# A change to a kernel

A Trainium2 kernel in Tile. Each change is traced through the code before it is run; then its result is given, and at the end why.

## The inputs

From the reference program:

~~~python
D_MODEL = 1024
BATCH = 1
SEQ = 1024
DEPTH = 1
CHUNK = 64
N_MEM = 256
GDN_HEAD_DIM = 128
GDN_WIDTH = D_MODEL
GDN_HEADS = GDN_WIDTH // GDN_HEAD_DIM
CONV_WIDTH = 4
GLA_HEADS = 4
GLA_KEY_WIDTH = D_MODEL // 2
GLA_VAL_WIDTH = D_MODEL
GLA_KEY_DIM = GLA_KEY_WIDTH // GLA_HEADS
GLA_VAL_DIM = GLA_VAL_WIDTH // GLA_HEADS
GLA_GATE_RANK = 16
GLA_GATE_TAU = 16.0
XATTN_HEADS = 4
XATTN_HEAD_DIM = D_MODEL // XATTN_HEADS
D_FF = 4 * D_MODEL
NORM_EPS = 1e-6
IN_SIZES = (GDN_WIDTH, GDN_WIDTH, GDN_WIDTH, GDN_WIDTH, GDN_HEADS, GDN_HEADS,
            GLA_KEY_WIDTH, GLA_KEY_WIDTH, GLA_VAL_WIDTH, GLA_VAL_WIDTH, GLA_GATE_RANK,
            D_MODEL, D_MODEL)
IN_WIDTH = 4 * GDN_WIDTH + 2 * GDN_HEADS + 2 * GLA_KEY_WIDTH + 2 * GLA_VAL_WIDTH + GLA_GATE_RANK + 2 * D_MODEL
kernel_name = "hybrid_gdn_gla_gated_merge_xattn_sqrelu"
_drawn_inputs = setup_inputs
def setup_inputs(seed: int = 0) -> dict:
    key = jax.random.key(seed)
    ks = iter(jax.random.split(key, 32))
    nrm = lambda shape, scale: jax.random.normal(next(ks), shape, jnp.float32) * scale
    gain = lambda n: 1.0 + nrm((DEPTH, n), 0.02)
    a_log = jnp.log(jax.random.uniform(next(ks), (DEPTH, GDN_HEADS), jnp.float32, 1.0, 16.0))
    dt = jnp.exp(jax.random.uniform(next(ks), (DEPTH, GDN_HEADS), jnp.float32, np.log(1e-3), np.log(1e-1)))
    dt_bias = dt + jnp.log(-jnp.expm1(-dt))
    return {
        "x": nrm((BATCH, SEQ, D_MODEL), 1.0),
        "mem": nrm((BATCH, N_MEM, D_MODEL), 1.0),
        "norm_mix_g": gain(D_MODEL),
        "w_in": nrm((DEPTH, D_MODEL, IN_WIDTH), D_MODEL ** -0.5),
        "gdn_conv_w": nrm((DEPTH, CONV_WIDTH, 3 * GDN_WIDTH), CONV_WIDTH ** -0.5),
        "gdn_a_log": a_log,
        "gdn_dt_bias": dt_bias,
        "gdn_norm_g": gain(GDN_HEAD_DIM),
        "gla_w_gate2": nrm((DEPTH, GLA_GATE_RANK, GLA_KEY_WIDTH), GLA_GATE_RANK ** -0.5),
        "gla_b_gate": nrm((DEPTH, GLA_KEY_WIDTH), 0.1),
        "gla_norm_g": gain(GLA_VAL_DIM),
        "w_branch_gdn": nrm((DEPTH, GDN_WIDTH, D_MODEL), GDN_WIDTH ** -0.5),
        "w_branch_gla": nrm((DEPTH, GLA_VAL_WIDTH, D_MODEL), GLA_VAL_WIDTH ** -0.5),
        "w_out": nrm((DEPTH, D_MODEL, D_MODEL), D_MODEL ** -0.5),
        "norm_xattn_g": gain(D_MODEL),
        "norm_mem_g": gain(D_MODEL),
        "xattn_wq": nrm((DEPTH, D_MODEL, D_MODEL), D_MODEL ** -0.5),
        "xattn_wk": nrm((DEPTH, D_MODEL, D_MODEL), D_MODEL ** -0.5),
        "xattn_wv": nrm((DEPTH, D_MODEL, D_MODEL), D_MODEL ** -0.5),
        "xattn_wo": nrm((DEPTH, D_MODEL, D_MODEL), D_MODEL ** -0.5),
        "norm_mlp_g": gain(D_MODEL),
        "mlp_w1": nrm((DEPTH, D_MODEL, D_FF), D_MODEL ** -0.5),
        "mlp_w2": nrm((DEPTH, D_FF, D_MODEL), D_FF ** -0.5),
        "norm_final_g": 1.0 + nrm((D_MODEL,), 0.02),
    }
def setup_inputs(seed=0):
    import zlib
    import numpy as np
    out = dict(_drawn_inputs(seed))
    spreads = {}
    factors = {'norm_mix_g': 3.325,
     'gdn_norm_g': 8.0,
     'gla_b_gate': 3.995,
     'gla_norm_g': 8.0,
     'norm_xattn_g': 8.0,
     'norm_mem_g': 8.0,
     'norm_mlp_g': 14.066,
     'norm_final_g': 8.426}
    for name, (base, spread) in spreads.items():
        noise = np.random.default_rng([zlib.crc32(name.encode()), seed]).standard_normal(out[name].shape)
        drawn = base * np.exp(spread * noise) if base else spread * noise
        out[name] = __import__('jax').numpy.asarray(drawn.astype(out[name].dtype))
    for name, factor in factors.items():
        out[name] = (out[name] * factor).astype(out[name].dtype)
    return out
~~~

## The kernel

This version passes the check below. Parts that the changes do not touch are left out, as marked.

~~~python
import heapq
from collections import deque
from contextlib import ExitStack
import numpy as np
import concourse.bass as bass
import concourse.tile as tile
from concourse import mybir
from concourse.masks import make_identity
F32 = mybir.dt.float32
F32R = mybir.dt.float32r
AF = mybir.ActivationFunctionType
ALU = mybir.AluOpType
AX = mybir.AxisListType
MUL, ADD, SUB = ALU.mult, ALU.add, ALU.subtract
P = 128
D = 1024
T = 1024
NB = 8
MEM = 256
GH = 8
LH = 4
XH = 4
EPS = 1e-6
HALF = 512
NEG = -1.0e30
NFILL = 4
GF = (8, 32, 18, 24, 24, 16, 8)
RAWS = 4
DK = 15
LA, FLU = 3, 84
RING = 4
SC0, FL, V0 = 36, 14, 400
DIRP, FW = (6,), 5
EXB, THB, GLOV, TE = 7, 1, (0, 2, 4, 6), 1
FA, FB, FC, FD, FE, FG, FH, FI = 18, 24, 30, 20, 48, 24, 3, 0
SE = ((0, 0, 0, 0, 0, 0, 0, 0), (0, 1, 0, 1, 1, 1, 0, 1), (0, 1, 0, 1, 0, 1, 0, 0))
FF = ((24, 24), (24, 24))
LR = 5
LOVU = (5,)
LOV = (0, 2, 5)
GLG, GN, GE = 1, (0, 1, 1, 2), 1
ZA = "z"
DH = ((0, 1, 2, 3), (4, 5, 6, 7), (), ())
XF = (4, 12, 10, 8)
SF, PF0, PUF = 11, 4, 3
QLOV = (0, 2, 5)
def c3(t):
    return t.rearrange("p (c t) -> p c t", t=P)
def bcol(t, n):
    return t.rearrange("p (c t) -> p c t", t=1).broadcast_to([P, t.shape[1], n])
OPCODES = ("Matmult", "Activation", "TensorTensor", "TensorScalarPtr", "DMACopy", "Memset", "TensorCopy", "TensorReduce",
           "Reciprocal", "StreamTranspose", "TensorScalarAffineSelect")
ENGINES = {mybir.EngineType.PE: "tensor", mybir.EngineType.DVE: "vector", mybir.EngineType.Activation: "scalar",
           mybir.EngineType.Pool: "gpsimd", mybir.EngineType.SP: "sync"}
ROUNDS, TOP, PAD = 4, 228656, 128
HOLD = 20000
WAITS, MARGIN = {"vector": 150}, 20000
def size(ap):
    n = 1
    for _, w in ap.ap[1:]:
        n *= w
    return n
class Op:
    dma = port = False
    bytes = own = 0
    def __init__(self, ins, flex):
        eng = self.eng = ENGINES[ins.engine]
        ins_, outs = [[x for x in q if getattr(x, "bass_ap", None) is not None] for q in (ins.ins, ins.outs)]
        n = size(outs[0])
        psum = lambda x: x.bass_ap.tensor.name[:3] in ("pd_", "ps_")
        self.name, self.opcode, self.acc = ins.name, ins.opcode, []
        for w, q in enumerate((ins_, outs)):
            for x in q:
                if x.bass_ap.tensor.name[:4] == "out_":
                    continue
                lo = hi = x.bass_ap.offset
                for st, k in x.ap[1:]:
                    hi += st * (k - 1)
                p = x.ap[0][0]
                if p > 1:
                    lo, hi = lo % p, hi - lo + lo % p
                if psum(x):
                    lo, hi = 0, HALF
                self.acc.append((x.bass_ap.tensor.name, lo, hi, w))
        sums = ins.opcode == "TensorTensor"
        two = sum(size(x) > 1 and not psum(x) for x in ins_) > 1
        self.flex = flex and sums and two and n > 16
        wide = max([n] + [size(x) for x in ins_])
        cols = sum(size(x) == 1 for x in ins_) if n > 1 else 0
        step = lambda x: size(x) > 1 and x.ap[-1][0] not in (0, 1) or len(x.ap) > 2 and x.ap[-1][1] * x.ap[-2][1] > 1 and x.ap[-2][0] == 1
        rough = any(step(x) for x in ins_ + outs)
        scan = getattr(ins, "is_tensor_tensor_scan", False)
        vec = 65 + wide * 1.042 + 58 * min(cols, 1)
        if scan:
            vec = 65 + wide * 2.08
        elif ins.opcode == "StreamTranspose":
            vec = (830 if rough else 90) + wide * 1.042
        elif ins.opcode == "Reciprocal" or n <= 16 and wide <= 16:
            vec = 82
        pool = {"Memset": 20 + n * 0.875, "TensorScalarAffineSelect": 140 + n * 0.89, "TensorCopy": 140 + n * 0.9}
        self.costs = costs = {"vector": vec, "gpsimd": 245 + n * 1.98 if sums else pool.get(ins.opcode, 100 + n)}
        if sums and n <= 16:
            costs["gpsimd"] = 330 + 160 * n
        if ins.opcode == "DMACopy":
            self.dma, self.cost, self.lat = True, 60, 2600
            self.bytes = n * 4 * outs[0].ap[0][1]
        elif eng == "tensor":
            m = size(ins_[0])
            if ins.is_transpose:
                self.cost = m * 0.85
            elif ins_[0].dtype == F32R:
                self.cost = m * 0.4427 + (4 if m < HALF else 0)
            else:
                self.cost = max(m, size(ins_[1])) * 1.667 + 8
            self.lat = 205
        elif eng == "scalar":
            self.cost = (60 if psum(ins_[0]) else 95) + n * (1.71 if rough else 0.834) + 90 * min(cols, 1) + 90 * (len(outs) > 1)
            self.lat, self.own = 140, 130
        else:
            self.port = eng == "gpsimd" or two
            self.place(eng)
    def place(self, eng):
        self.eng, self.cost = eng, self.costs[eng]
        self.lat, self.own = {"vector": (125, 115), "gpsimd": (120, 120)}[eng]
class Mark:
    eng, port, dma, flex, acc, cost, lat, own, opcode = "mark", False, False, False, (), 0, 0, 0, ""
    def __init__(self, pool, at):
        self.pool, self.at = pool, at
class Plan:
    def __init__(self, tc):
        self.tc, self.marks, self.calls = tc, [], []
        self.ops, self.pools, self.tiles, self.top = [], {}, {}, {"left": [], "right": [], "psum": []}
    def trace(self):
        return self.tc.nc.cur_bb.bb.instructions
    def pool(self, pool, side, bufs):
        below = self.top[side] = [p for p in self.top[side] if p["open"]]
        self.pools[id(pool)] = q = {"side": side, "below": list(below), "tags": {}, "open": True, "bufs": bufs, "pool": pool,
                                    "marks": [m for m in self.marks if (m.pool["side"] == "psum") == (side == "psum")]}
        below.append(q)
        return q
    def close(self, q):
        q["open"] = False
        self.marks.append(Mark(q, len(self.trace())))
    def extent(self, q):
        w = lambda p: sum(n * k for n, k in p["tags"].values())
        base, n = sum(w(b) for b in q["below"]), w(q)
        return (TOP - base - n, TOP - base) if q["side"] == "right" else (base, base + n)
    def tile(self, pool, tag, bufs, name, nbytes):
        q = self.pools[id(pool)]
        n, k = q["tags"].get(tag, (0, 0))
        q["tags"][tag] = max(n, nbytes), max(k, bufs or q["bufs"])
        self.tiles[name] = q, tag, nbytes
    def place(self, name):
        q, tag, nbytes = self.tiles[name]
        lo = self.extent(q)[0]
        for t, (n, k) in q["tags"].items():
            if t == tag:
                return lo, lo + n * k
            lo += n * k
    def depend(self):
        ops = self.ops
        at = {id(o): i for i, o in enumerate(ops)}
        ends, room = {}, {}
        of = {id(q): k for k, q in self.pools.items()}
        for k, q in self.pools.items():
            a, b = self.extent(q)
            over = [m for m in q["marks"] if self.extent(m.pool)[0] < b + PAD and a < self.extent(m.pool)[1] + PAD]
            ends[k] = [at[id(m)] for m in over]
            room[k] = [of[id(m.pool)] for m in over]
        end = {}
        for i, o in enumerate(ops):
            for t, *_ in o.acc:
                if t in self.tiles:
                    end[t] = i
        old_of, holds, prev, newest = {}, {}, {}, {}
        for t in dict.fromkeys(t for o in ops for t, *_ in o.acc if t in self.tiles):
            q, tag, _ = self.tiles[t]
            k = of[id(q)], tag
            h = holds.setdefault(k, [])
            prev[t] = newest.get(k)
            newest[k] = t
            if len(h) >= q["tags"][tag][1]:
                old_of[t] = min(h, key=end.get)
                h.remove(old_of[t])
            h.append(t)
        uses, tiles_of = {t: set() for t in self.tiles}, {k: [] for k in of.values()}
        live, base, roots = {}, {}, {}
        deps, later, first = [], [[] for _ in ops], [set() for _ in ops]
        for i, o in enumerate(ops):
            d = set()
            if o.eng == "mark":
                for t in tiles_of[of[id(o.pool)]]:
                    first[i].update(uses[t])
            for t, lo, hi, w in o.acc:
                if t not in live:
                    live[t], base[t] = [], []
                    if t in self.tiles:
                        k = of[id(self.tiles[t][0])]
                        if t in old_of:
                            base[t] = [uses[old_of[t]]]
                        else:
                            a, b = self.place(t)
                            for r in room[k]:
                                for old in tiles_of[r]:
                                    x, y = self.place(old)
                                    if x < b + PAD and a < y + PAD:
                                        base[t].append(uses[old])
                        tiles_of[k].append(t)
                if t in self.tiles:
                    first[i].update(ends[of[id(self.tiles[t][0])]])
                    uses[t].add(i)
                ps = t[:3] in ("pd_", "ps_")
                old = {j for j, l, h, wj in live[t] if (w or wj or ps) and l <= hi and lo <= h and j != i}
                d |= old
                if not old:
                    later[i] += base[t]
                if t in self.tiles and not old:
                    if prev[t]:
                        first[i].add(roots[prev[t]])
                    roots.setdefault(t, i)
                if w:
                    live[t] = [x for x in live[t] if not (lo <= x[1] and x[2] <= hi) or x[0] == i]
                live[t].append((i, lo, hi, w))
            deps.append(d)
        for i, d in enumerate(deps):
            d.update(*later[i])
            d.discard(i)
            first[i].discard(i)
        self.first = first
        return deps
    def latest(self, deps, at, end):
        ops, n = self.ops, len(self.ops)
        last = [end] * n
        users, order = [0] * n, []
        for d in deps:
            for j in d:
                users[j] += 1
        todo = [i for i in range(n) if not users[i]]
        while todo:
            i = todo.pop()
            o = ops[i]
            s = last[i] = at[i] if o.eng == "tensor" else last[i] - o.cost
            for j in deps[i]:
                q = ops[j]
                if q.eng != "tensor":
# ... lines 246 to 252 left out
        users, after = [[] for _ in range(n)], [[] for _ in range(n)]
# ... lines 254 to 266 left out
        def arrive(i):
            if ops[i].eng == "mark":
                start[i] = ready[i]
                return done(after[i], ready[i], ops[i], 0)
            if ops[i].dma:
                ready[i] = max(ready[i], prio[i] - HOLD)
            heapq.heappush(wait_q["flex" if ops[i].flex else ops[i].eng], (ready[i], i))
            heapq.heappush(events, ready[i])
        def done(us, e, o, lat, own=0):
            for u in us:
                ready[u] = max(ready[u], e + (own if o.eng == ops[u].eng and not o.dma else lat))
                left[u] -= 1
                if not left[u]:
                    arrive(u)
# ... lines 281 to 367 left out
    def apply(self, made):
        ins = [i for i in self.trace() if i.engine in ENGINES and i.opcode in OPCODES]
        assert [i.opcode for i in ins] == made[2]
        for q in made[0]:
            for i, j in zip(q, q[1:]):
                self.tc.add_manual_dep(ins[j], ins[i].name, mybir.DependencyInfo(
                    mybir.DependencyClass.NoSync, mybir.DependencyReason.DATA))
class Either:
    def __init__(self, nc, plan, made, name):
        self.nc, self.plan, self.made, self.name = nc, plan, made, name
    def __getattr__(self, op):
        name = self.name
        if op == "tensor_tensor":
            k = len(self.plan.calls)
            self.plan.calls.append(len(self.plan.trace()))
            name = self.made and self.made[1][k] or name
        return getattr(getattr(self.nc, name), op)
class Chip:
    def __init__(self, nc, plan, made):
        self.sync, self.scalar, self.tensor = nc.sync, nc.scalar, nc.tensor
        self.vector, self.gpsimd = (Either(nc, plan, made, e) for e in ("vector", "gpsimd"))
class Planned(Exception):
    pass
class Layer:
    def __init__(self, ctx, tc, a, made):
        self.ctx, self.tc, self.a, self.plan, self.made = ctx, tc, a, Plan(tc), made
        self.nc = Chip(tc.nc, self.plan, made)
        self.n = 0
        self.dense = deque()
    def name(self, s):
        self.n += 1
        return f"{s}_{self.n}"
    def pool(self, ctx, name, side, bufs=1):
        p = ctx.enter_context(self.tc.tile_pool(name=name, bufs=bufs, side=side, reuse_waits="tile"))
        ctx.callback(self.plan.close, self.plan.pool(p, side, bufs))
        return p
    def pad(self, pool, nbytes, *first):
        for shape, tag, bufs in first:
            self.til(pool, shape, tag, F32R if tag == "wop" else F32, bufs)
        self.nc.gpsimd.memset(self.til(pool, [P, nbytes // 4], "pad", bufs=1)[:, 0:1], 0.0)
    def til(self, pool, shape, tag, dt=F32, bufs=None):
        return self.made_in(pool, shape, dt, tag, self.name(tag), bufs)
    def made_in(self, pool, shape, dt, tag, name, bufs):
        kw = {} if bufs is None else {"bufs": bufs}
        t = pool.tile(list(shape), dt, tag=tag, name=name, **kw)
        self.plan.tile(pool, tag, bufs, (t if isinstance(t, bass.AP) else t[:]).tensor.name, 4 * int(np.prod(shape[1:])))
        return t
    def psd(self):
        return self.made_in(self.ps, [P, HALF], F32, "d", self.name("pd"), 4)
    def pss(self):
        return self.made_in(self.ps, [P, HALF], F32, "s", self.name("ps"), 4)
    def load(self, dst, src):
        self.nc.sync.dma_start(dst, src)
    def push(self, name, gen):
        self.dense.append((name, gen))
    def fill(self, n):
        while n > 0 and self.dense:
            try:
                next(self.dense[0][1])
                n -= 1
            except StopIteration:
                self.dense.popleft()
    def until(self, name):
        while any(k == name for k, _ in self.dense):
            try:
                next(self.dense[0][1])
            except StopIteration:
                self.dense.popleft()
    def drain(self):
        while self.dense:
            self.fill(1)
    CHAIN = (0, 1, 0, 0, 4, 0, 4)
    def bank(self, banks, unit, p, new):
        k = unit, self.CHAIN[p]
        if p == k[1]:
            banks[k] = new()
        return banks[k], p == k[1]
    def mm3(self, out, pairs, first=True, last=True, more=False):
        nc = self.nc
        n = len(pairs)
        for i, ((lh, ll), (rh, rl)) in enumerate(pairs):
            nc.tensor.matmul(out, lh, rh, start=first and i == 0, stop=False, skip_group_check=more)
            yield
            nc.tensor.matmul(out, lh, rl, start=False, stop=False, skip_group_check=more)
            yield
            nc.tensor.matmul(out, ll, rh, start=False, stop=last and i == n - 1, skip_group_check=more)
            yield
    def all3(self, out, pairs):
        for _ in self.mm3(out, pairs):
            pass
    def hk(self, k, half):
        t = self.hb[k % 2, half]
        return t[:, 0, k // 2], t[:, 1, k // 2]
    def g_fm(self, getw, evict):
        w = getw()
        yield
        for half in range(2):
            pt = self.psd()
            yield from self.mm3(pt, [((w[0][:, k], w[1][:, k]), self.hk(k, half)) for k in range(NB)])
            evict(half, pt)
    def rsqrt(self, pool, v, n):
        nc = self.nc
        y = self.til(pool, [P, 8], "rs_y", bufs=2)[:, :n]
        t = self.til(pool, [P, 8], "rs_t", bufs=2)[:, :n]
        o = self.til(pool, [P, 8], "rs_o", bufs=3)[:, :n]
        nc.gpsimd.tensor_tensor(y, v, self.mhalf[:, :n], ALU.pow)
        nc.vector.tensor_tensor(t, y, y, MUL)
        nc.vector.tensor_tensor(t, t, v, MUL)
        nc.vector.tensor_scalar(t, t, -0.5, 1.5, MUL, ADD)
        nc.vector.tensor_tensor(o, y, t, MUL)
        return o
    def split(self, raw, hi, lo, lo_eng=None):
        nc = self.nc
        nc.scalar.activation(hi, raw, AF.Copy)
        (lo_eng or nc.gpsimd).tensor_tensor(lo, raw, hi.bitcast(F32), SUB)
    def wunit(self, wp, src, lo_eng=None):
        hi = self.til(wp, [P, NB, P], "whi", F32R, bufs=2)
        lo = self.til(wp, [P, NB, P], "wlo", F32R, bufs=2)
        for i in range(2):
            s = slice(4 * i, 4 * i + 4)
            raw = self.til(wp, [P, 4, P], "raw", bufs=2)
            self.load(raw, src[:, s])
            self.split(raw, hi[:, s], lo[:, s], lo_eng)
        return hi, lo
# ... lines 492 to 504 left out
    def transpose4(self, srcs):
        pt = self.pss()
        for i, s in enumerate(srcs):
            self.nc.tensor.transpose(pt[:, i * P:(i + 1) * P], s, self.ident)
        return pt
    def slot(self, name, shape=(NB, HALF), dt=F32R):
        pool = self.bp if name[0] == "A" else self.bp2
        return self.til(pool, (P,) + shape, name, dt, bufs=1)
    def colsum(self, out, src, n):
        for i in range(n):
            self.nc.tensor.matmul(out[:, i:i + 1], src[:, i * P:(i + 1) * P], self.ones, start=True, stop=True)
    def rms_cols(self, pool, acc, n, scale=1.0 / D):
        pt = self.pss()
        self.colsum(pt, acc, n)
        v = self.til(pool, [P, 16], "n_v", bufs=2)[:, :n]
        self.nc.vector.tensor_scalar(v, pt[:, :n], scale, EPS, MUL, ADD)
        return self.rsqrt(pool, v, n)
    def rows_of(self, r, n):
        pt = self.pss()
        for i in range(n):
            self.nc.tensor.matmul(pt[:, i * P:(i + 1) * P], r[:, i:i + 1].broadcast_to([P, P]), self.ident,
                                  start=True, stop=True)
        return pt
    def sumsq_add(self, pool, acc, blk, src, eng, tag, bufs):
        nc = self.nc
        if blk == 0:
            nc.scalar.activation(acc, src, AF.Square)
            return
        q = self.til(pool, [P, HALF], tag, bufs=bufs)[:, :src.shape[1]]
        nc.scalar.activation(q, src, AF.Square)
        eng.tensor_tensor(acc, acc, q, ADD)
    def scaled_split(self, pool, src, g, rb, hi, lo, lo_eng, tag, bufs):
        q = self.til(pool, [P, HALF], tag, bufs=bufs)
        self.nc.vector.scalar_tensor_tensor(q, src, g, rb, MUL, MUL)
        self.split(q, hi, lo, lo_eng)
# ... lines 540 to 563 left out
    def phase0(self, xp, gp):
        nc, a = self.nc, self.a
        with ExitStack() as ctx:
# ... lines 567 to 570 left out
            def mem_piece(i):
                self.load(mraw[:, 2 * i:2 * i + 2], a["memT"][:, 2 * i:2 * i + 2])
                for k in (2 * i, 2 * i + 1):
                    g = self.g_mem[:, k:k + 1]
                    nc.scalar.activation(mT[:, 0, k], mraw[:, k], AF.Copy, scale=g)
                    nc.vector.scalar_tensor_tensor(mT[:, 1, k], mraw[:, k], g, mT[:, 0, k].bitcast(F32), MUL, SUB)
            xs = self.xs = []
            def load_x(half, ks):
                if len(xs) == half:
                    xs.append(self.til(xp, [P, NB, HALF], "x", bufs=2))
                for k in ks:
                    k = slice(2 * k, 2 * k + 2)
                    self.load(xs[half][:, k], a["xT"][:, k, half * HALF:(half + 1) * HALF])
            def sums(src, w):
                acc = self.til(sp, [P, HALF], "acc", bufs=3)[:, :w]
                for k in range(NB):
                    self.sumsq_add(sp, acc, k, src[:, k], nc.vector, "sq", 4)
                return acc
            kpts, rm = [], []
            def put_k(u, pt):
                q = self.til(sp, [P, 2, MEM], "kraw", bufs=2)
                t = self.til(sp, [P, 2, 2, MEM], "kv", F32R, bufs=2)
                nc.vector.tensor_tensor(q, pt.rearrange("p (a b) -> p a b", a=2), rm[1], MUL)
                self.split(q, t[:, 0], t[:, 1], nc.vector)
                nc.scalar.dma_start(self.Kd[u], t.bitcast(F32))
# ... lines 596 to 630 left out
            def x_norm(half, acc, n):
                r = self.rms_cols(sp, acc, 4)
                self.fill(n)
                rb = self.rows_of(r, 4)
                for k in range(NB):
                    x = xs[half][:, k]
                    nc.vector.scalar_tensor_tensor(x, x, self.g_mix[:, k:k + 1], rb, MUL, MUL)
                    hi, lo = self.hk(k, half)
                    self.split(x, hi, lo, nc.vector if k % 3 == 2 else nc.gpsimd)
# ... lines 640 to 659 left out
            self.until("V0")
            self.fill(XF[0])
            x_norm(0, acc, XF[3])
            acc = sums(xs[1], HALF)
            self.until("V1")
            for i in range(4):
                self.push_gate(i, lambda src: self.wpart(src, [NB, P], self.nc.vector), gp, "tg", 4)
            self.fill(XF[1])
            x_norm(1, acc, XF[2])
            nc.sync.dma_start(self.b12d, xs[1][:, 0:NB:2])
            self.padded()
# ... lines 671 to 685 left out
    def late_h(self, src, get):
        t = self.slot("A1b", (2, 4, HALF))
        for i in range(0, 4, 2):
            raw = get().rearrange("p (k t) -> p k t", k=2)
            self.load(raw, src[:, i:i + 2])
            self.split(raw, t[:, 0, i:i + 2], t[:, 1, i:i + 2], self.nc.vector)
        return t
    def log1p(self, e, w):
        nc = self.nc
        nc.scalar.activation(w, e, AF.Copy, bias=1.0)
        nc.vector.scalar_tensor_tensor(e, w, 1.0, e, SUB, SUB)
        nc.scalar.activation(w, w, AF.Ln)
        nc.vector.tensor_tensor(w, w, e, SUB)
    def scan128(self, out, x):
        one = self.ones[:x.shape[0]].broadcast_to([x.shape[0], P])
        for c in range(NB):
            s = slice(c * P, (c + 1) * P)
            self.nc.vector.tensor_tensor_scan(out[:, s], one, x[:, s], 0.0, MUL, ADD)
# ... lines 704 to 723 left out
    def decay_cols(self, gb):
        nc = self.nc
        pt = self.pss()
        for c in range(NB):
            nc.tensor.transpose(pt[:, c * 64:(c + 1) * 64], gb[:, c * P:(c + 1) * P], self.ident[:64, :64])
        nc.vector.tensor_copy(self.tm, pt.rearrange("p (a b c) -> p a b c", b=2, c=32)[:, :, :, 0:GH])
        nc.scalar.activation(self.geg, self.tm[:, :, 0], AF.Exp)
    def ext(self, sp):
        return self.til(sp, [P, T], "ex", bufs=EXB)
    def into(self, dest, scale=1.0, done=None):
        nc = self.nc
        def add(o, pt, x):
            if scale == 1.0:
                nc.vector.tensor_tensor(o, pt, x, ADD)
            else:
                nc.vector.scalar_tensor_tensor(o, pt, scale, x, MUL, ADD)
# ... lines 740 to 760 left out
    def gla_dense(self, evicts, after=None):
# ... lines 762 to 782 left out
    def gla_qk(self, sp):
        qk = [self.til(sp, [P, T], "qk", bufs=2) for _ in range(2)]
        return qk, self.into(lambda i, half: qk[i][:, half * HALF:(half + 1) * HALF], float(P) ** -0.25)
    def push_gla_v(self, sp, h):
        v = [self.til(sp, [P, NB, 256], "v", bufs=2) for _ in range(2)]
        def dest(e):
            return lambda i, half: v[i][:, 4 * half + 2 * e:4 * half + 2 * e + 2].rearrange("p a b -> p (a b)")
        self.push(f"v{h}", self.gla_dense([[self.into(dest(e)) for e in range(2)]]))
        return v
    def push_gla_r(self, sp, h, after=None):
        nc = self.nc
        sr = [self.ext(sp) for _ in range(2)]
        def done(j, half):
            x = sr[j][:, half * HALF:(half + 1) * HALF]
            th = self.til(self.tp, [P, HALF], "th", bufs=THB)
            nc.scalar.activation(th, x, AF.Tanh, scale=0.5)
            nc.vector.scalar_tensor_tensor(x, th, 1.0, x, ADD, MUL)
        self.push(f"r{h}", self.gla_dense([self.into(lambda j, half: sr[j][:, half * HALF:(half + 1) * HALF], 1.0, done)],
                                          after))
        return sr
    def push_z(self, sp, p, after=None):
        nc = self.nc
        z = [self.til(sp, [P, T], "z", bufs=2) for _ in range(2)]
        def done(j, half):
            s = slice(half * HALF, (half + 1) * HALF)
            th = self.til(self.tp, [P, HALF], "th", bufs=THB)
            nc.scalar.activation(th, z[j][:, s], AF.Tanh, scale=0.5)
            nc.vector.scalar_tensor_tensor(z[j][:, s], th, 1.0, z[j][:, s], ADD, MUL)
            nc.sync.dma_start(self.zd[2 * p + j][:, s], z[j][:, s])
        self.push(f"z{p}", self.gla_dense([self.into(lambda j, half: z[j][:, half * HALF:(half + 1) * HALF], 1.0, done)], after))
# ... lines 813 to 857 left out
    def gla_scores(self, sp, qd, kd, xc, kdec):
        nc = self.nc
        AT = c3(self.ext(sp))
# ... lines 861 to 880 left out
    def gla_scan(self, sp, AT, kdt, qdec, v, ge, nfill):
        nc = self.nc
        ss = self.til(sp, [P, NB], "ss", bufs=2)
        S = None
        for c in range(NB):
# ... lines 886 to 892 left out
            if c < NB - 1:
# ... lines 894 to 898 left out
                S = S2
# ... lines 900 to 904 left out
    def gla_norm(self, sp, v, ss):
        nc = self.nc
        vv = self.til(sp, [P, NB], "vv", bufs=2)
        nc.vector.tensor_scalar(vv, ss, 1.0, EPS, MUL, ADD)
        f = self.rsqrt(sp, vv, NB)
        for g in range(2):
            gs = slice(g * 4, g * 4 + 4)
            nc.vector.tensor_tensor(v[:, gs], v[:, gs], bcol(f[:, gs], 256), MUL)
    def gla_out(self, sp, h, o, sr):
        nc = self.nc
        put = self.spill(self.obd, h)
        oT = [self.ext(sp) for _ in range(2)]
        for g in range(2):
            s = slice(g * HALF, (g + 1) * HALF)
            for j in range(2):
                pt = self.transpose4([o[:, g * 4 + i, j * P:(j + 1) * P] for i in range(4)])
                nc.vector.scalar_tensor_tensor(oT[j][:, s], pt, self.g_gla[:, j:j + 1], sr[j][:, s], MUL, MUL)
                put(j, g, oT[j][:, s])
    def queue_gla(self):
        a = self.a
        self.wr = deque()
        qk, r, v = a["w_lqk"], a["w_lr"], a["w_lv"]
        vs = [[[v[2 * i + h][j] for h in range(2) for j in range(2)]] for i in range(2)]
        z = a["w_gz"]
        self.wq = deque((4, q) for q in ([a["w_sg"][0], qk[0]], vs[0], [r[0]], [z[0]], [qk[1]], [r[1]], [z[1]], [qk[2]], vs[1],
                                         [r[2]], [z[2]], [qk[3]], [r[3]], [z[3]]))
# ... lines 931 to 940 left out
            def done(i, half):
                if i == 1:
                    x = g4[:, half * HALF:(half + 1) * HALF]
                    nc.scalar.activation(x, x, AF.Tanh, scale=0.5)
                    nc.sync.dma_start(self.tgd[4][:, half * HALF:(half + 1) * HALF], x)
# ... lines 946 to 985 left out
                    def after(p):
                        if p == 3:
                            self.hb[0, 1] = self.late_h(self.b12d, lambda: self.til(self.wp, [P, T], "raw", bufs=RAWS))
# ... lines 989 to 1030 left out
    def load_decay(self, sp, h, st):
        dm = st["dm"] = self.til(sp, [P, NB, P], "dm", bufs=2)
        self.load(dm.rearrange("p a b -> p (a b)"), self.dmd[h])
        st["kf"], st["ge"] = self.kf[:, h], self.gge[:, h]
    def sumsq(self, sp, pt, ss):
        for i in range(4):
            jk = self.til(sp, [P, P], "jk", bufs=1)
            self.nc.scalar.activation(jk, pt[:, i * P:(i + 1) * P], AF.Square, accum_out=ss[:, i:i + 1])
    def gdn_keys(self, sp, sq, h, st):
# ... lines 1040 to 1058 left out
        NT = st["NT"] = self.til(sp, [P, NB, P], "NT", bufs=2)
# ... lines 1060 to 1068 left out
    def gdn_queries(self, sp, sq, st):
        nc = self.nc
        k, q, dm = st["k"], st["q"], st["dm"]
        AT = st["AT"] = self.til(sq, [P, NB, P], "AT", bufs=2)
# ... lines 1073 to 1085 left out
    def gdn_subst(self, sp, sq, sts):
        nc = self.nc
        C = self.til(sq, [P, 32, 32], "X", bufs=2)
# ... lines 1089 to 1097 left out
        X = self.til(sq, [P, 32, 32], "X", bufs=2)
# ... lines 1099 to 1110 left out
        PT, PF = self.subPT, self.til(sp, [P, 16, P], "PF", bufs=1)
        nc.gpsimd.memset(PF, 0.0)
        def place(dst, src, b, vector):
            q = slice(32 * b, 32 * b + 32)
            d = dst[q, :, q].rearrange("p u i -> p i u")
            if vector:
                nc.vector.tensor_copy(d, src[q, :, 0:16])
            else:
                nc.scalar.activation(d, src[q, :, 0:16], AF.Copy)
# ... lines 1120 to 1126 left out
    def gdn_inverse(self, sts, PF, nfill):
        nc = self.nc
        PT = self.subPT
# ... lines 1130 to 1136 left out
        for k in range(3):
            n, s = 96 - 32 * k, slice(32 + 32 * k, P)
            for NT, u, v in groups:
                pt = self.pss()
                for i in range(4):
                    Z = PT[:, v + i, s] if k == 0 else NT[:, u + i, s]
# ... lines 1143 to 1150 left out
    def gdn_v(self, sp, st):
        nc = self.nc
        v = st["v"] = self.til(sp, [P, NB, P], "v", bufs=2)
        for g in range(2):
            pt = self.transpose4([st["vT"][:, 4 * g + i, :] for i in range(4)])
            gs = slice(4 * g, 4 * g + 4)
            nc.vector.tensor_tensor(v[:, gs, :], c3(pt), bcol(st["vs"][:, gs], P), MUL)
# ... lines 1158 to 1206 left out
    def load_z(self, sq, h, st):
        z = self.til(sq, [P, 32, 32], "X", bufs=2)
        st["sz"] = z.rearrange("p a b -> p (a b)")
        self.load(st["sz"], self.zd[h])
    def gdn_norm(self, sp, st):
        nc = self.nc
        v = st["v"]
        vv = self.til(sp, [P, NB], "vv", bufs=2)
        nc.vector.scalar_tensor_tensor(vv, st["ss"], 1.0 / P, st["eq"], MUL, ADD)
        f = self.rsqrt(sp, vv, NB)
        nc.gpsimd.tensor_tensor(v, v, bcol(f, P), MUL)
    def gdn_out(self, h, st):
        nc = self.nc
        for g in range(2):
            s = slice(g * HALF, (g + 1) * HALF)
            pt = self.transpose4([st["v"][:, g * 4 + i, :] for i in range(4)])
            nc.vector.scalar_tensor_tensor(st["sz"][:, s], pt, self.g_gdn, st["sz"][:, s], MUL, MUL)
# ... lines 1224 to 1236 left out
    def push_gate(self, i, getw, sp, tag="tg", tbufs=3, width=HALF):
        nc = self.nc
        def evict(half, pt):
            t = self.til(sp, [P, width], tag, bufs=tbufs)[:, :HALF]
            nc.scalar.activation(t, pt, AF.Tanh, scale=0.5)
            nc.sync.dma_start(self.tgd[i][:, half * HALF:(half + 1) * HALF], t)
        self.push(f"g{i}", self.g_fm(lambda: getw(self.a["w_gate"][i]), evict))
    def phase_gdn(self, wp):
        nc, a = self.nc, self.a
        with ExitStack() as ctx:
# ... lines 1247 to 1255 left out
            def push_keys(hs):
                sts = [{}, {}]
                for h, st in zip(hs, sts):
                    st["k"] = self.til(sp, [P, NB, P], "k", bufs=4)
                    self.push_conv(wp, sp, sq, f"k{h}", GH + h, a["w_gdn"][3 * h], lambda acc, st=st: st["k"])
                return sts
# ... lines 1262 to 1267 left out
            for p in range(GH // 2):
# ... lines 1269 to 1273 left out
                    def out(acc, st=st):
                        st["vT"] = c3(acc)
                        return st["vT"]
# ... lines 1277 to 1295 left out
                PF = self.gdn_subst(sp, sq, sts)
# ... lines 1297 to 1323 left out
    NEW = (0, 2, 3, 1, 4, 5, 6)
    def op_tile(self, ops, p):
        if p not in ops:
            n = ops.get("SL", self.SL)[p]
            pool = self.lp if n == "t4" else self.xp if n == "x4" else None
            ops[p] = self.til(pool, [P, 2, 4, HALF], n, F32R, bufs=1) if pool else self.slot(n, (2, 4, HALF))
        return ops[p]
    def put_op(self, ops, p, k, x, eng=None):
        t = self.op_tile(ops, p)
        self.split(x, t[:, 0, k], t[:, 1, k], eng or self.nc.vector)
    def staged(self, sp, src, both=True):
        self.nraw += 1
        raw = self.til(sp, [P, HALF], "e", bufs=3) if both is None or both and self.nraw % 5 < 3 else \
            self.til(self.lp, [P, HALF], "rawa", bufs=2)
        self.load(raw, src)
        return raw
    def late_op(self, sp, ops, p, src, ks):
        for k in ks:
            self.nraw += 1
            raw = self.til(sp, [P, HALF], "acc", bufs=2) if self.nraw % 2 else self.til(self.lp, [P, HALF], "rawa", bufs=2)
            self.load(raw, src(p, k))
            self.put_op(ops, p, k, raw)
    def load_op(self, sp, ops, p, src, ks, both=True, eng=None):
        for k in ks:
            self.put_op(ops, p, k, self.staged(sp, src(p, k), both), eng)
    def load_ops(self, sp, ops, src, ks, both=True, eng=None):
        return lambda p: self.load_op(sp, ops, p, src, ks, both, eng)
# ... lines 1351 to 1374 left out
    def spill(self, dst, k, eng=None):
        return self.blocks(lambda p, x: self.nc.sync.dma_start(dst[p][:, k], x), eng or self.nc.gpsimd)
    def direct(self, ops, k):
        return self.blocks(lambda p, x: self.put_op(ops, p, k, x, self.nc.gpsimd if p in DIRP else None), self.nc.vector, False)
    def queue_w(self):
        a = self.a
        pairs = ((0, 1), (2, 3))
        self.wr = deque()
        q = [(4, [w[u] for u in us]) for w in (a["w_bgla"], a["w_bgdn"]) for us in pairs]
        q += [(4, [a["w_out"][u]]) for u in range(4)]
        q += [(4, [a["xq"][u]]) for u in range(4)]
        q += [(4, [a["xo"][u] for u in us]) for us in pairs]
        q += [(4, [a["w1"][u] for u in us]) for us in [(0, 1)] + [(u,) for u in range(2, 14)] + [(14, 15)]]
        self.wq = deque(q)
    def fetch_w(self):
        if not self.wq:
            return
        n, srcs = self.wq.popleft()
        rs = []
        for src in srcs:
            rs.append([self.til(self.wp, [P, n, 256], "raw", bufs=RAWS) for _ in src])
            for t, x in zip(rs[-1], src):
                self.load(t, x)
        self.wr.append((n, rs))
# ... lines 1399 to 1421 left out
    def plain_w(self):
        if not self.wr:
            self.fetch_w()
        n, (r,) = self.wr.popleft()
        ops = {}
        for i in range(2):
            for j in range(2):
                t = ops[i, j] = self.til(self.wp, [P, 2, n, P], "wop", F32R, bufs=RING)
                self.split(r[j][:, :, i * P:(i + 1) * P], t[:, 0], t[:, 1])
        self.fetch_w()
        return ops
# ... lines 1433 to 1460 left out
        def add(o, pt, x, op):
            nc.vector.tensor_tensor(o, pt, x, op)
# ... lines 1463 to 1496 left out
        def add(o, pt, s):
            if scale == 1.0:
                nc.vector.tensor_tensor(o, pt, s, ADD)
            else:
                nc.vector.scalar_tensor_tensor(o, pt, scale, s, MUL, ADD)
        def fin(i, half, s):
            eng.tensor_tensor(xb(i, half), s, xb(i, half), ADD)
            if done:
                done(i, half, s)
# ... lines 1506 to 1558 left out
            def more():
                if n[0] < len(srcs):
                    self.load(t[:, n[0] % NB], srcs[n[0]])
                    n[0] += 1
            def get():
                n[1] += 1
                return t[:, (n[1] - 1) % NB]
# ... lines 1566 to 1569 left out
        def yb_done(u):
            def done(i, half, x):
                nc.vector.scalar_tensor_tensor(x, get(), 1.0, x, ADD, MUL)
                self.nc.sync.dma_start(self.m1d[2 * u + i][:, hs(half)], x)
                more()
            return done
        def yb(us, after):
            return self.wino(ob, [self.sums(sp, yb_done(u)) for u in us], after=after)
# ... lines 1578 to 1590 left out
        def put(blk, half, c):
            hi, lo = mT[half]
            self.split(c, hi[:, blk], lo[:, blk], nc.vector)
# ... lines 1594 to 1609 left out
        def after(p):
            for half in range(2):
                if p == 2 * half + 1:
                    mT[half] = (self.slot(self.SL[2 * half]), self.slot(self.SL[2 * half + 1]))
                    while held:
                        put(*held.pop())
                    for blk in range(4):
                        put(blk, half, self.staged(sp, self.md[blk][:, half]))
        def ya(us, last):
            return self.wino(oa, [self.sums(sp, ya_done(u, last)) for u in us], after=after if last else None)
# ... lines 1620 to 1625 left out
    def sq_sum(self, sp):
        self.acc = [self.til(sp, [P, HALF], "acc", bufs=2) for _ in range(2)]
        first = [0, 0]
        def add(blk, half):
            self.sumsq_add(sp, self.acc[half], first[half], self.xT[half][:, blk], self.nc.vector, "e", 3)
            first[half] = 1
        return add
# ... lines 1633 to 1636 left out
        def operand(u):
            def sink(p, x):
                if p in self.QL4 and u < 3:
                    nc.sync.dma_start(self.qd[p][:, u], x)
                else:
                    self.put_op(qo, p, u, x)
            return self.blocks(sink, nc.gpsimd, False)
        def early(p):
            self.load_op(sp, qo, p, lambda p, k: self.qd[p][:, k], range(3))
# ... lines 1646 to 1670 left out
    def phase_attn(self, sp):
# ... lines 1672 to 1681 left out
        def scales(half):
            r = self.rms_cols(sp, self.acc[half], 4)
            rs[half] = self.til(sp, [P, 2, 4], "rsc", bufs=2)
            for i, f in enumerate((sc, -sc)):
                nc.vector.tensor_scalar(rs[half][:, i], r, f, None, MUL)
        def load_kv(h):
            self.load(kv[:, 0, h % 2].bitcast(F32), self.Kd[h])
            self.load(kv[:, 1, h % 2].bitcast(F32), self.Vd[h])
        made = {}
        def half(g):
            for y in g:
                if y == "half":
                    return
                yield
# ... lines 1696 to 1699 left out
            def add(o, pt, x):
                nc.vector.tensor_tensor(o, pt, x, ADD)
# ... lines 1702 to 1723 left out
        def put_q(h):
            if h:
                room.extend(home[h - 1, i, half] for i in range(2) for half in range(2))
            for i, half in ((1, 0), (0, 1), (1, 1)):
                home[h, i, half] = q = room.pop()
                self.split(made[h][i, half], q[:, 0], q[:, 1], nc.vector)
            if h < XH - 1:
                self.push(f"q{h + 1}", queries(h + 1))
        def flush():
# ... lines 1733 to 1735 left out
            for mb in range(2):
# ... lines 1737 to 1739 left out
                nc.vector.tensor_tensor(t[:, 1], pt, t[:, 0].bitcast(F32), SUB)
            self.fill(PF0)
            v = kv[:, 1, h % 2]
            for i in range(2):
# ... lines 1744 to 1751 left out
        def softmax(g, i, pt, ps):
            mx = self.til(sp, [P, 1], "mx", bufs=4)
            nc.vector.tensor_reduce(mx, pt[:, :MEM], AX.X, ALU.max)
            nc.vector.tensor_scalar(mx, mx, rs[g][:, 1, i:i + 1], None, MUL)
            if i % 2 == 0:
                ee.append(self.til(sp, [P, 2, MEM], "e", bufs=3))
            e = ee[-1][:, i % 2]
            sm = self.til(sp, [P, 1], "smx", bufs=4)
            nc.scalar.activation(e, pt[:, :MEM], AF.Exp, bias=mx, scale=rs[g][:, 0, i:i + 1], accum_out=sm)
            nc.vector.reciprocal(sm, sm)
            nc.scalar.activation(e, e, AF.Copy, scale=sm)
            ps.append(e)
        def done(u, put):
            def f(i, half, t):
                blk = 2 * u + i
                if t is None:
                    t = self.til(sp, [P, HALF], "e", bufs=3)
                nc.scalar.activation(t, self.xT[half][:, blk], AF.Copy, scale=self.g_mlp[:, blk:blk + 1])
                put(i, half, t)
            return f
        def pu(us, puts, after=None):
            return self.wino(op,
                             [self.into_x(sp, u, 1.0, done(u, put), eng=after and nc.vector, chained=True) for u, put in zip(us, puts)],
                             after=after, chained=True, early=not after)
        ee = []
        def scores(h, g):
            k, ps = kv[:, 0, h % 2], []
            for i in range(4):
                pt = self.pss()
                ts = slice(i * P, (i + 1) * P)
                self.all3(pt[:, :MEM], [((home[h, b, g][:, 0, ts], home[h, b, g][:, 1, ts]), (k[:, 0, b], k[:, 1, b])) for b in range(2)])
                softmax(g, i, pt, ps)
                self.fill(SF if h < XH - 1 else PUF)
                if i == 1 and pend:
                    flush()
            pend.append((h, g, ps))
# ... lines 1788 to 1842 left out
        def relu2(put):
            def done(i, half, x):
                nc.scalar.activation(x, x, AF.Relu)
                nc.scalar.activation(x, x, AF.Square)
                put(i, half, x)
            return done
        def up(us, order=range(7), after=None, lov=LOV):
            puts = [self.spill(self.ad[u // 4], u % 4, nc.vector if u < 2 else None) if u < 15 else
                    lambda i, half, x: nc.sync.dma_start(self.ald[:, 2 * half + i], x) for u in us]
            return self.wino(self.mo, [self.sums(sp, relu2(put)) for put in puts],
                             order, after, lov)
# ... lines 1854 to 1912 left out
        def w_last():
            for d in range(2):
                for j in range(2):
                    raw = self.til(self.wp, [P, HALF], "raw", bufs=RAWS)
                    self.load(raw, a["w2l"][:, j, d * HALF:(d + 1) * HALF])
                    wl[d, j] = t = self.til(self.wp, [P, 2, HALF], "wop", F32R, bufs=RING)
                    self.split(raw, t[:, 0], t[:, 1])
# ... lines 1920 to 1946 left out
        def last(s, acc):
            half, o = s.start // HALF, s.start % HALF
            n = s.stop - s.start
            for blk in range(NB):
                cs = slice(blk % 4 * P, (blk % 4 + 1) * P)
                pt = self.psd()
                yield from self.mm3(pt[:, :n], [((wl[blk // 4, j][:, 0, cs], wl[blk // 4, j][:, 1, cs]),
                                                 (ab[half, j][:, 0, o:o + n], ab[half, j][:, 1, o:o + n]))
                                                for j in range(2)])
                x = self.xT[half][:, blk, o:o + n]
                nc.vector.tensor_tensor(x, pt[:, :n], x, ADD)
                self.sumsq_add(sp, acc, blk, x, (nc.vector, nc.gpsimd)[SE[0 if n == HALF else 1 if o == 0 else 2][blk]], "q", 4)
# ... lines 1959 to 2018 left out
    def final_rms(self, sp, s, acc):
        nc = self.nc
        m = (s.stop - s.start) // P
        pt = self.pss()
        self.colsum(pt, acc, m)
        v = self.v[:, s.start // P:s.stop // P]
        ve = self.til(sp, [P, 16], "n_v", bufs=2)[:, :m]
        nc.vector.scalar_tensor_tensor(ve, v, EPS, v, MUL, MUL)
        nc.vector.scalar_tensor_tensor(ve, pt[:, :m], 1.0 / D, ve, MUL, ADD)
        return self.rsqrt(sp, ve, m)
# ... lines 2029 to 2046 left out
    def run(self):
        tc = self.tc
        self.ps = self.ctx.enter_context(tc.tile_pool(name="ps", bufs=4, space=bass.MemoryType.PSUM))
        self.plan.pool(self.ps, "psum", 4)
        dp = self.ctx.enter_context(tc.tile_pool(name="dram", bufs=1, space=bass.MemoryType.DRAM))
        dt = lambda shape, n: dp.tile(list(shape), F32, tag=n, name=n)
# ... lines 2053 to 2115 left out
def _units(w, cols, n):
    w = w[:, cols]
    width = w.shape[1] // n
    return np.ascontiguousarray(w.reshape(8, P, n, width).transpose(2, 1, 0, 3))
def _pairs(w):
    return w.reshape(4, 2, P, -1, 256).transpose(3, 1, 2, 0, 4)
def _layout(i):
# ... lines 2123 to 2127 left out
    A = {}
# ... lines 2129 to 2174 left out
def kernel(**inputs):
# ... lines 2176 to 2178 left out
    while True:
        nc = bacc.Bacc("TRN2", target_bir_lowering=False, num_devices=1, dynamic_dma_scratch_size=512)
        a = {}
        for name, v in layout.items():
            arrays[f"in_{name}_dram"] = v
            a[name] = nc.dram_tensor(f"in_{name}_dram", v.shape, mybir.dt.from_np(v.dtype), kind="ExternalInput").ap()
        a["rows"] = nc.dram_tensor("out_1_dram", (2 * P, D), F32, kind="ExternalOutput").ap()
        a["out"] = nc.dram_tensor("out_0_dram", (D, T), F32, kind="ExternalOutput").ap()
# ... lines 2187 to 2198 left out
~~~

## The check

Each version is built for the chip and then run in the instruction-level simulator with its race detector on. The run must end, and the outputs must be finite and agree with the reference within bounds. A version can fail by a data race, a semaphore race, a deadlock, NaN or inf, wrong values, a read of memory that it has not written, or a refusal by the build. The simulator fills memory that was never written with NaN and refuses most reads of bytes that still belong to an earlier tile. Tile gives a tile its slot at its first write; tiles of one tag take their slots in the order in which the code first writes them, while other ready work may be reordered; a deadlock over slots is found when the kernel is built.

## Change 1, to the kernel above

~~~diff
--- before.py
+++ after.py
@@ -41,8 +41,8 @@
 GLG, GN, GE = 1, (0, 1, 1, 2), 1
 ZA = "z"
 DH = ((0, 1, 2, 3), (4, 5, 6, 7), (), ())
-XF = (4, 12, 10, 8)
-SF, PF0, PUF = 11, 4, 3
+XF = (4, 0, 30, 8)
+SF, PF0, PUF = 11, 4, 2
 QLOV = (0, 2, 5)
 def c3(t):
     return t.rearrange("p (c t) -> p c t", t=P)
~~~

### Trace

1. The diff has one hunk with two lines. `XF = (4, 12, 10, 8)` becomes `(4, 0, 30, 8)`: index 1 goes from 12 to 0 and index 2 from 10 to 30. `SF, PF0, PUF = 11, 4, 3` becomes `11, 4, 2`: only `PUF` alters. No shape, tag, bank, dtype or DRAM index is named in the hunk; every altered number is a fill count.

2. The use of `XF[1]` is `self.fill(XF[1])`, between the `push_gate` loop and `x_norm(1, acc, XF[2])`. `fill(n)` runs `while n > 0 and self.dense`, so `fill(0)` returns at once. Before, 12 `next` calls ran on the head of `dense`. By then `self.until("V1")` has emptied everything up to V1, so the head is g0 unless other units were pushed after V1 on an unprinted line. In `g_fm`, the first `next` runs `getw()` and yields; the following ones each issue a matmul of `mm3`. Twelve steps meant one weight load plus 11 of the 24 matmuls for half 0.

3. The use of `XF[2]` is inside `x_norm`: `r = self.rms_cols(sp, acc, 4)`, `self.fill(n)`, `rb = self.rows_of(r, 4)`, then the loop that writes `self.hk(k, half)`. Now n is 30 for half 1. Question: does a generator step within these 30 reach half 1 of g0, whose operands `self.hk(k, 1)` are written only after the fill?

4. Counting g0: step 1 is `getw`; steps 2 to 25 yield the 24 matmuls of half 0 (8 k times 3). Step 26 resumes after matmul 24: `mm3` ends, `evict(0, pt)` runs, then half 1 begins with `pt = self.psd()` and its argument list `self.hk(k, 1) for k in range(NB)`, and it issues matmul 1 of half 1. Steps 26 to 30 issue five matmuls on half 1, k = 0 (three) and k = 1 (two). In the old code the total by that point was 12 + 10 = 22, which is step 22, inside half 0 (matmul 21). The old total stayed below 25; the new total is 30. An offset in the counts would need an unprinted pushed unit or unprinted fills between `until("V1")` and the fill; the printed lines between are only the push loop.

5. Does anything write `hb[*, 1]` before? `hk` returns `t[:, 0, k // 2], t[:, 1, k // 2]` of `self.hb[k % 2, half]`. The printed writer is `self.split(x, hi, lo, ...)` in `x_norm(1, ...)`, after `self.fill(n)`. `x_norm(0, ...)` writes half 0 only. The allocation of `hb` is on an unprinted line; if the tiles are made beforehand, `hk` returns tiles with no write yet. `late_h` reassigns `hb[0, 1]` much later, in the GLA phase. So matmul 1 of half 1 is traced with rhs `hk(0, 1)` before its split.

6. Might V units pushed before consume the steps? `until(name)` loops `while any(k == name ...)` and pops the head until none of that name remains, so V1 and everything ahead is gone. Units behind V1 in the queue would have to be there to absorb steps. Between `until("V0")` and `until("V1")` lie `fill(XF[0])`, with count 4, and `x_norm(0, acc, XF[3])`, with count 8, which consume V1 or what is left. These small counts are consistent with V1 being last. The gates read both halves of `hb`.

7. Effect: the tracker makes dependencies by program order, so a read traced before its write takes no RAW edge to that write; the split becomes a later writer that waits on the read. The matmul reads an SBUF tile whose slot has no first write. Tile gives a slot at the first write, so a read comes with either no slot or bytes never written. Had the slot held earlier bytes, they would still be NaN or another tile's. Whether the build rejects the read of an unassigned tile, or the simulator refuses it, both are a read of unwritten memory.

8. Also, `made` is a planned order: `apply` asserts `[i.opcode for i in ins] == made[2]`. The plan is made from a trace of the same new code on a partly printed loop in `kernel`, so the sequence changes consistently. `depend` records accesses in trace order and would not repair the order.

9. `PUF` is used in `self.fill(SF if h < XH - 1 else PUF)` for h = 3: 4 score blocks for each g, one step fewer each. The filler there is `pu`, built by `wino`, whose inner lines are unprinted. Its remaining steps run later through drain or `until`; a smaller count delays a reader further behind its writers. It closes as the lesser change.

10. Ranking: the read of `hk(0, 1)` and `hk(1, 1)` before `x_norm(1)` splits them is fixed by program order, on every schedule. The PUF change gives no earlier fault. The forecast is a failure by a read of never-written memory, first met at g0's 25th matmul; the remaining doubt is an unprinted unit behind V1.

Verdict before the run: it reads memory that it has not written, or goes out of bounds (chance of passing: 6 in 100).

### Result

The version read memory that it had not written, or went out of bounds.

~~~text
RuntimeError: Attempt to read data for sbuf tensor A1b_15_226 (id: 20) accessed memory that's uninitialized
~~~

## Trying a fix

Steps 4 and 5 found this. `A1b_15_226` carries the tag that `late_h` uses for `hb[0, 1]`, so it is likely the operand tile of `hk(0, 1)`. `XF[2]` must stop at 25, one `getw` step plus 24 half-0 matmuls; `XF[1]` can stay 0.

~~~diff
--- before.py
+++ after.py
@@ -42,5 +42,5 @@
 ZA = "z"
 DH = ((0, 1, 2, 3), (4, 5, 6, 7), (), ())
-XF = (4, 0, 30, 8)
+XF = (4, 0, 25, 8)
 SF, PF0, PUF = 11, 4, 2
 QLOV = (0, 2, 5)
~~~

Step 25 yields after the last half-0 matmul of g0; the eviction and the first read of half 1 need a 26th step, which now comes after `x_norm` has split half 1. Only three more matmuls than the old total of 22 come before that point, with no new allocation. The remaining risk is `PUF = 2`: fewer steps per score block may delay `pu` behind an unprinted reader, a fault the first one would have hidden. Chance of passing: 86 in 100.

The patched version passed the check.

The pass confirms that the half-1 read came too early and that 25 steps stay clear of it. It also clears `PUF` at 2, for this check only; the patched version was not run on a chip. The patch cures the fault. It gives up five of the 30 fill steps and keeps `XF[1]` at 0. Nothing guards the bound at 25. The link from the tile to `hb[0, 1]` was a guess at a left-out line, marked as likely.

## Why change 1 failed

The rule comes from the code: a read takes its data from writes traced before it. The half-1 operands are split only after `self.fill(n)` in `x_norm`, while the gate units are already in the queue. These lines were protected before the change only by the fill total, 12 + 10 = 22, which ended inside half 0.

A chip would be harmed too: the code lets the matmul read stale SBUF bytes before the split writes them, giving wrong gate values (not run).

The trace in hindsight. The forecast was right. Steps 3 and 4 decided it, and both hold. Steps 5 and 6 rested on left-out lines: where `hb` is made, and whether any unit stood behind V1. If the named tile is the first `hb[0, 1]`, the message shows that it was made before its split, and that any unit behind V1 took at most four of the 30 steps; it does not show that there was none. It also settles the alternative in step 7: the build accepted the read and the simulator refused it. Step 9 leaned on the left-out body of `wino`. The patched version keeps `PUF` at 2 and passed, so that change is not a fault under this check.

To carry over. When a change moves fill counts around a generator queue, add the steps that fall to the generator from its push to the operand's write, leaving out those that units ahead of it take, and compare the total with the step at which the generator first reads that operand; here that step was 26, so the total could be at most 25.
